# A change to a kernel

A Trainium2 kernel in Tile. Each change is traced through the code before it is run; then its result is given, and at the end why.

## The reference

~~~python
import jax, jax.numpy as jnp
from jax import lax
import numpy as np
D_MODEL = 2048
BATCH = 1
SEQ = 256
DEPTH = 1
CHUNK = 64
N_META = 16
D_MIX = D_MODEL
D_POOL = D_MIX // 2
POOL_WINDOWS = (2, 4, 8, 16)
N_POOL_GROUPS = len(POOL_WINDOWS)
POOL_GROUP = D_POOL // N_POOL_GROUPS
D_ATT = D_MIX - D_POOL
HEAD_DIM = 128
N_HEADS = D_ATT // HEAD_DIM
D_IN = D_POOL + 3 * D_ATT + N_HEADS
D_FF = ((8 * D_MODEL // 3 + 255) // 256) * 256
Q_BLOCK = 128
EPS = 1e-6
kernel_name = "hymba_pool_fox_macaron_block"
def rmsnorm(x, g):
    xf = x.astype(jnp.float32)
    y = xf * lax.rsqrt(jnp.mean(xf * xf, axis=-1, keepdims=True) + EPS)
    return (y * g.astype(jnp.float32)).astype(x.dtype)
def swiglu(x, w_gate, w_up, w_down):
    return (jax.nn.silu(x @ w_gate) * (x @ w_up)) @ w_down
def pool_mixer(p, pool_w, pool_scale):
    B, L, _ = p.shape
    pg = p.reshape(B, L, N_POOL_GROUPS, POOL_GROUP)
    c = jnp.cumsum(pg.astype(jnp.float32), axis=1)
    c = jnp.pad(c, ((0, 0), (1, 0), (0, 0), (0, 0)))
    win = jnp.array(POOL_WINDOWS, dtype=jnp.int32)
    end = jnp.arange(1, L + 1, dtype=jnp.int32)[:, None]
    start = jnp.maximum(end - win[None, :], 0)
    gidx = jnp.arange(N_POOL_GROUPS, dtype=jnp.int32)[None, :]
    window_sum = c[:, end, gidx] - c[:, start, gidx]
    count = (end - start).astype(jnp.float32)[None, :, :, None]
    pooled = (window_sum / count - pg.astype(jnp.float32)).astype(p.dtype)
    mixed = jnp.einsum('blgc,gcd->blgd', pooled, pool_w)
    return mixed.reshape(B, L, D_POOL) * pool_scale
def fox_attention(q, k, v, log_f):
    B, L, H, Dh = q.shape
    scale = 1.0 / np.sqrt(Dh).astype(np.float32)
    cum = jnp.cumsum(log_f, axis=-1)
    n_blocks = -(-L // Q_BLOCK)
    Lp = n_blocks * Q_BLOCK
    qp = jnp.pad(q, ((0, 0), (0, Lp - L), (0, 0), (0, 0)))
    cqp = jnp.pad(cum, ((0, 0), (0, 0), (0, Lp - L)))
    qb = qp.reshape(B, n_blocks, Q_BLOCK, H, Dh).transpose(1, 0, 2, 3, 4)
    cqb = cqp.reshape(B, H, n_blocks, Q_BLOCK).transpose(2, 0, 1, 3)
    kpos = jnp.arange(L, dtype=jnp.int32)
    def one_block(args):
        qi, cqi, bi = args
        qpos = bi * Q_BLOCK + jnp.arange(Q_BLOCK, dtype=jnp.int32)
        s = jnp.einsum('bqhd,bkhd->bhqk', qi, k).astype(jnp.float32) * scale
        s = s + (cqi[:, :, :, None] - cum[:, :, None, :])
        s = jnp.where(qpos[:, None] >= kpos[None, :], s, -jnp.inf)
        pr = jax.nn.softmax(s, axis=-1)
        return jnp.einsum('bhqk,bkhd->bqhd', pr.astype(v.dtype), v)
    out = lax.map(one_block, (qb, cqb, jnp.arange(n_blocks, dtype=jnp.int32)))
    out = out.transpose(1, 0, 2, 3, 4).reshape(B, Lp, H * Dh)
    return out[:, :L]
def setup_inputs(seed: int = 0) -> dict:
    key = jax.random.key(seed)
    ks = jax.random.split(key, 20)
    f32 = jnp.float32
    def nrm(k, shape, s):
        return jax.random.normal(k, shape, f32) * s
    def gain(k, shape):
        return 1.0 + 0.05 * jax.random.normal(k, shape, f32)
    return {
        "x": jax.random.normal(ks[0], (BATCH, SEQ, D_MODEL), f32),
        "meta_tokens": nrm(ks[1], (N_META, D_MODEL), 1.0),
        "ffn1_norm": gain(ks[2], (DEPTH, D_MODEL)),
        "ffn1_w_gate": nrm(ks[3], (DEPTH, D_MODEL, D_FF), D_MODEL ** -0.5),
        "ffn1_w_up": nrm(ks[4], (DEPTH, D_MODEL, D_FF), D_MODEL ** -0.5),
        "ffn1_w_down": nrm(ks[5], (DEPTH, D_FF, D_MODEL), D_FF ** -0.5),
        "mix_norm": gain(ks[6], (DEPTH, D_MODEL)),
        "w_in": nrm(ks[7], (DEPTH, D_MODEL, D_IN), D_MODEL ** -0.5),
        "b_forget": jax.random.uniform(ks[8], (DEPTH, N_HEADS), f32, minval=1.0, maxval=5.0),
        "q_norm": gain(ks[9], (DEPTH, HEAD_DIM)),
        "k_norm": gain(ks[10], (DEPTH, HEAD_DIM)),
        "pool_w": nrm(ks[11], (DEPTH, N_POOL_GROUPS, POOL_GROUP, POOL_GROUP), POOL_GROUP ** -0.5),
        "pool_scale": 1.0 + 0.1 * jax.random.normal(ks[12], (DEPTH, D_POOL), f32),
        "w_out": nrm(ks[13], (DEPTH, D_MIX, D_MODEL), D_MIX ** -0.5),
        "ffn2_norm": gain(ks[14], (DEPTH, D_MODEL)),
        "ffn2_w_gate": nrm(ks[15], (DEPTH, D_MODEL, D_FF), D_MODEL ** -0.5),
        "ffn2_w_up": nrm(ks[16], (DEPTH, D_MODEL, D_FF), D_MODEL ** -0.5),
        "ffn2_w_down": nrm(ks[17], (DEPTH, D_FF, D_MODEL), D_FF ** -0.5),
    }
def reference(x, meta_tokens, ffn1_norm, ffn1_w_gate, ffn1_w_up, ffn1_w_down, mix_norm, w_in,
              b_forget, q_norm, k_norm, pool_w, pool_scale, w_out, ffn2_norm, ffn2_w_gate,
              ffn2_w_up, ffn2_w_down):
    B = x.shape[0]
    meta = jnp.broadcast_to(meta_tokens[None].astype(x.dtype), (B, N_META, D_MODEL))
    h = jnp.concatenate([meta, x], axis=1)
    L = h.shape[1]
    for i in range(DEPTH):
        h = h + 0.5 * swiglu(rmsnorm(h, ffn1_norm[i]), ffn1_w_gate[i], ffn1_w_up[i], ffn1_w_down[i])
        u = rmsnorm(h, mix_norm[i])
        z = u @ w_in[i]
        o = D_POOL
        p = z[..., :o]
        q = z[..., o:o + D_ATT].reshape(B, L, N_HEADS, HEAD_DIM)
        k = z[..., o + D_ATT:o + 2 * D_ATT].reshape(B, L, N_HEADS, HEAD_DIM)
        v = z[..., o + 2 * D_ATT:o + 3 * D_ATT].reshape(B, L, N_HEADS, HEAD_DIM)
        f_logit = z[..., o + 3 * D_ATT:]
        pool_out = pool_mixer(p, pool_w[i], pool_scale[i])
        q = rmsnorm(q, q_norm[i])
        k = rmsnorm(k, k_norm[i])
        log_f = jax.nn.log_sigmoid(f_logit.astype(jnp.float32) + b_forget[i].astype(jnp.float32))
        att_out = fox_attention(q, k, v, log_f.transpose(0, 2, 1))
        mix = jnp.concatenate([pool_out, att_out.astype(pool_out.dtype)], axis=-1)
        h = h + mix @ w_out[i]
        h = h + 0.5 * swiglu(rmsnorm(h, ffn2_norm[i]), ffn2_w_gate[i], ffn2_w_up[i], ffn2_w_down[i])
    return h[:, N_META:]
_drawn_inputs = setup_inputs
def setup_inputs(seed=0):
    import zlib
    import numpy as np
    out = dict(_drawn_inputs(seed))
    spreads = {}
    factors = {'q_norm': 6.121, 'k_norm': 6.045, 'ffn2_norm': 3.357}
    for name, (base, spread) in spreads.items():
        noise = np.random.default_rng([zlib.crc32(name.encode()), seed]).standard_normal(out[name].shape)
        drawn = base * np.exp(spread * noise) if base else spread * noise
        out[name] = __import__('jax').numpy.asarray(drawn.astype(out[name].dtype))
    for name, factor in factors.items():
        out[name] = (out[name] * factor).astype(out[name].dtype)
    return out
~~~

## The kernel

This version passes the check below. Parts that the changes do not touch are left out, as marked.

~~~python
from contextlib import ExitStack
import concourse.bass as bass
import concourse.tile as tile
from concourse import mybir
from concourse._compat import with_exitstack
from concourse.masks import make_causal_mask, make_identity
F32 = mybir.dt.float32
F32R = mybir.dt.float32r
BF16 = mybir.dt.bfloat16
AF = mybir.ActivationFunctionType
ALU = mybir.AluOpType
P = 128
D = 2048
ND = D // P
FF = 5632
NF = FF // P
META = 16
SEQ = 256
L = META + SEQ
NH = 8
EPS = 1e-6
HALF = 8
KHALVES = ((0, HALF), (HALF, ND))
THIRDS = ((0, 16), (16, 32), (32, 44))
WINDOWS = (2, 4, 8, 16)
G1, GM, G2, GQ, GK, PSC, BF = 0, 16, 32, 48, 49, 50, 58
NPAR = 64
GLO = 32
@with_exitstack
def hymba_block(ctx: ExitStack, tc: tile.TileContext, t, out: bass.AP):
    nc = tc.nc
    const = ctx.enter_context(tc.tile_pool(name="const", bufs=1))
# ... lines 33 to 47 stand in the diff
    nc.vector.memset(zero, 0.0)
    zero = zero.bitcast(BF16)
    warm = ps_a("warm")
    for _ in range(9):
        nc.tensor.matmul(warm, zero[:, :P], zero[:, :512], start=True, stop=True)
    ones = tmp.tile([P, L], F32, tag="eb", name="one")[:, :P]
    nc.vector.memset(ones, 1.0)
    onesr = const.tile([P, P], F32R, tag="onesr", name="onesr")
    nc.vector.tensor_copy(onesr, ones)
    ident = const.tile([P, P], F32, tag="ident", name="ident")
    make_identity(nc, ident)
    identb = const.tile([P, P], BF16, tag="identb", name="identb")
    make_identity(nc, identb)
# ... lines 61 to 67 stand in the diff
        nc.sync.dma_start(
# ... lines 69 to 75 stand in the diff
            nc.vector.tensor_tensor(out=lo, in0=src, in1=hi.bitcast(F32), op=ALU.subtract)
        else:
            nc.scalar.activation(hi, src, AF.Copy, scale=scale)
            nc.vector.scalar_tensor_tensor(
                out=lo, in0=src, scalar=scale, in1=hi.bitcast(F32), op0=ALU.mult, op1=ALU.subtract
            )
        return x
    class Norm:
        def __init__(self, name, off):
            self.name, self.off, self.n, self.acc = name, off, L - off, None
            self.R = tmp1.tile([P, L], F32, tag="R", name=f"R_{name}")[:, : self.n]
        def add(self, i):
            sq = tmp.tile([P, L], F32, tag="sq", name=f"sq_{self.name}{i}")[:, : self.n]
            if self.acc is None:
                self.acc = tmp1.tile([P, L], F32, tag="acc", name=f"acc_{self.name}")[:, : self.n]
                nc.scalar.activation(self.acc, h[i][:, self.off :], AF.Square)
            else:
                nc.scalar.activation(sq, h[i][:, self.off :], AF.Square)
                nc.vector.tensor_add(self.acc, self.acc, sq)
        def finish(self):
            ps = ps_b(f"ps_{self.name}")[:, : self.n]
            nc.tensor.matmul(ps, onesr.bitcast(F32), self.acc, start=True, stop=True)
            v = tmp1.tile([P, L], F32, tag="nv", name=f"v_{self.name}")[:, : self.n]
            nc.vector.tensor_scalar(v, ps, 1.0 / D, EPS, op0=ALU.mult, op1=ALU.add)
            rsqrt(self.R, v, self.n, self.name)
    def rsqrt(out_, v, n, name):
        y = tmp1.tile([P, 2 * L], F32, tag="ry", name=f"ry_{name}")[:, :n]
        s = tmp1.tile([P, 2 * L], F32, tag="rs", name=f"rs_{name}")[:, :n]
        nc.scalar.activation(y, v, AF.Ln)
        nc.scalar.activation(y, y, AF.Exp, scale=-0.5)
        nc.vector.tensor_mul(s, y, y)
# ... lines 107 to 116 stand in the diff
        if n != SEQ or not apart:
            nc.tensor.matmul(ps[:, :n], wh, x[:, 0, :], start=first, stop=False)
            nc.tensor.matmul(ps[:, :n], wh, x[:, 1, :], start=False, stop=False)
            nc.tensor.matmul(ps[:, :n], wl, x[:, 0, :], start=False, stop=last)
            return
        if last:
            nc.tensor.matmul(ps[:, SEQ:], wl, x[:, 0, :], start=False, stop=False)
        nc.tensor.matmul(
            ps.rearrange("p (a n) -> p a n", a=2), wh, x, start=first, stop=last
        )
        if not last:
            nc.tensor.matmul(ps[:, SEQ:], wl, x[:, 0, :], start=False, stop=False)
    def halves(ps, n, apart):
        return [ps[:, :SEQ], ps[:, SEQ:]] if apart else [ps[:, :n]]
    def total(ps, n, name):
        if n != SEQ:
            return ps[:, :n]
        s = tmp.tile([P, L], F32, tag="pw", name=name)[:, :SEQ]
        nc.vector.tensor_reduce(
# ... lines 136 to 181 stand in the diff
        def gate_up(js, pieces, before):
            pss = {}
            def start():
                for j in js:
                    pss[j, 0], pss[j, 1] = ps_a(f"{name}g{j}"), ps_b(f"{name}u{j}")
            C(start)
            for k0, k1 in pieces:
                C(lambda k0=k0, k1=k1: before(k0, k1))
                for j in js:
                    for w in range(2):
                        def mul(whl, j=j, w=w, k0=k0, k1=k1):
                            for k in range(k0, k1):
                                mm3(pss[j, w], whl, x[k], k - k0, k == 0, k == ND - 1)
                        hf = k0 // HALF
                        W(wgu[j, w, hf, :, k0 - hf * HALF : k1 - hf * HALF, :], k1 - k0, mul)
            def evac():
                for j in js:
                    a = tmp.tile([P, L], F32, tag="ea", name=f"{name}a{j}")[:, :T]
                    b = tmp.tile([P, L], F32, tag="eb", name=f"{name}b{j}")[:, :T]
                    nc.vector.tensor_mul(a, total(pss[j, 0], T, f"{name}ta{j}"), norm.R)
                    nc.scalar.activation(a, a, AF.Silu)
                    nc.vector.tensor_mul(b, total(pss[j, 1], T, f"{name}tb{j}"), norm.R)
                    nc.vector.tensor_mul(b, b, a)
                    g[j] = split(b, T, f"g{j % 16}", name=f"{name}s{j}")
            return evac
        def down(d, third):
            f0, f1 = THIRDS[third]
            pss = {}
            apart = T == SEQ and (third, d) != (len(THIRDS) - 1, ND - 1)
            for s in range(f0, f1, HALF):
                nk = min(HALF, f1 - s)
                def mul(whl, s=s, nk=nk):
                    if s == f0:
                        pss[0] = ps_a(f"{name}d{third}_{d}")
                    for k in range(s, s + nk):
                        mm3(pss[0], whl, g[k], k - s, k == f0, k == f1 - 1, apart)
                W(wd[s // HALF, d, :, :nk, :], nk, mul)
            def evac():
                for part in halves(pss[0], T, apart):
                    nc.vector.scalar_tensor_tensor(
                        out=h[d][:, off:], in0=part, scalar=0.5, in1=h[d][:, off:],
                        op0=ALU.mult, op1=ALU.add,
                    )
                if third == len(THIRDS) - 1:
                    after(d)
            C(evac)
        for third, (f0, f1) in enumerate(THIRDS):
            held = []
            j = f0
            while j < f1:
# ... lines 232 to 238 left out
                if len(held) > 1 or j == 1:
                    C(norm.finish)
                for evac in held:
                    C(evac)
                held = []
            for d in range(ND):
                down(d, third)
    x1 = {}
    norm1 = Norm("n1", 0)
    def prep1(k0, k1):
        for k in range(k0, k1):
            x1[k] = split(h[k], L, f"x{k}", scale=par[:, G1 + k : G1 + k + 1], name=f"x1_{k}")
    def add1(k0, k1):
        for k in range(k0, k1):
            norm1.add(k)
    x2 = {}
    nm = {}
    def after1(d):
        if d == 0:
            nm["mix"] = Norm("nm", 0)
        nm["mix"].add(d)
        x2[d] = split(h[d], L, f"x{d}", scale=par[:, GM + d : GM + d + 1], name=f"x2_{d}")
    ffn("f1", t["wgu1"], t["wd1"], x1, norm1, 0, after1, (prep1, add1))
    cu = {}
    heads = [dict() for _ in range(NH)]
    mix = {}
    def in_tile(j, evac, off=0):
        pss = {}
        for hf in range(2):
            def mul(whl, hf=hf):
                if hf == 0:
                    pss[0] = ps_a(f"z{j}")
                for k in range(HALF):
                    kk = hf * HALF + k
                    mm3(pss[0], whl, x2[kk][:, :, off:], k, kk == 0, kk == ND - 1)
            W(t["win"][j, hf], HALF, mul)
        C(lambda: evac(total(pss[0], L - off, f"zt{j}")))
    def gates_tile(evac):
        pss = {}
        for hf in range(2):
            def mul(whl, hf=hf):
                if hf == 0:
                    pss[0] = ps_a("zf")
                for k in range(HALF):
                    kk = hf * HALF + k
                    for part in range(2):
                        nc.tensor.matmul(
# ... lines 286 to 292 stand in the diff
    p3 = tmp1.tile([P, SEQ], F32R, tag="p3", name="p3")
    def prepare():
        one = tmp.tile([P, L], F32, tag="sq", name="one2")
        nil = tmp.tile([P, L], F32, tag="sq", name="nil")
        nc.gpsimd.memset(one, 1.0)
        nc.gpsimd.memset(nil, 0.0)
        for pl in range(2):
            nc.scalar.copy(cu["k"][:, pl, :], one)
        for x in v3s + [p3]:
# ... lines 302 to 308 stand in the diff
        cu["q"][hd] = q
        for a, n in ((2, 0), (3, 1)):
            nc.gpsimd.dma_start(
                out=q[r + a : r + a + 1, :], in_=cu["c"][n][hd : hd + 1, META:]
            )
    def forget(ps):
        R = nm["mix"].R
        x, e, d, p = (
            tmp.tile([P, L], F32, tag=n, name=f"f_{n}")[:NH, :] for n in ("pz", "pz", "pm", "pm")
        )
        nc.scalar.copy(x, ps[GLO : GLO + NH, :])
        nc.vector.tensor_add(x, ps[:NH, :], x)
        nc.vector.tensor_mul(x, x, R[:NH, :])
        nc.vector.tensor_scalar_add(x, x, par[:NH, BF : BF + 1])
        nc.scalar.activation(e, x, AF.Abs)
        nc.scalar.activation(e, e, AF.Exp, scale=-1.0)
# ... lines 325 to 330 left out
        for c in (15, 13, 11, 9, 7, 5, 3):
            if c == 9:
                yield
            nc.vector.scalar_tensor_tensor(
                out=p, in0=p, scalar=1.0 / c, in1=d, op0=ALU.add, op1=ALU.mult
            )
        nc.vector.scalar_tensor_tensor(out=p, in0=p, scalar=1.0, in1=e, op0=ALU.add, op1=ALU.mult)
        yield
        nc.vector.tensor_scalar_min(x, x, 0.0)
        nc.vector.scalar_tensor_tensor(out=x, in0=p, scalar=-2.0, in1=x, op0=ALU.mult, op1=ALU.add)
        nc.vector.memset(p, 1.0)
        nc.vector.tensor_tensor_scan(
            out=d, data0=p, data1=x, initial=0.0, op0=ALU.mult, op1=ALU.add
        )
        yield
        c = [
            pool.tile([P, L], F32R, tag=tag, name=f"c{n}")[:NH, :]
            for n, (pool, tag) in enumerate(((tmp1, "cq0"), (tmp1, "cq1"), (tmp, "pr"), (tmp, "sq")))
        ]
        nc.scalar.copy(c[0], d)
        nc.vector.tensor_tensor(out=c[1], in0=d, in1=c[0].bitcast(F32), op=ALU.subtract)
        nc.scalar.activation(c[2], d, AF.Copy, scale=-1.0)
        nc.vector.scalar_tensor_tensor(
            out=c[3], in0=d, scalar=-1.0, in1=c[2].bitcast(F32), op0=ALU.mult, op1=ALU.subtract
# ... lines 355 to 360 left out
    def thrice(src, tag, lo, name):
        x = tmp.tile([P, 2, M3], F32R, tag=tag, name=name)[:, : src.shape[1], :]
        hi = [i for i in range(3) if i != lo]
# ... lines 364 to 370 left out
    def evac_kqv(hd, what):
        def f(ps):
            H = heads[hd]
            R = nm["mix"].R
            o = META if what == "q" else 0
            z = tmp.tile([P, L], F32, tag=f"z{what}", name=f"z{what}{hd}")[:, o:]
            nc.vector.tensor_mul(z, ps, R[:, o:])
            H[what] = z
            if what == "v":
                H["vm"] = thrice(z[:, None, :META], "vm", 1, f"vm{hd}")
            else:
                if "sq" not in H:
                    H["sq"] = tmp1.tile([P, 2 * L], F32, tag="nvkq", name=f"sqkq{hd}")
                part = slice(0, L) if what == "k" else slice(L, L + SEQ)
                nc.scalar.activation(H["sq"][:, part], z, AF.Square)
# ... lines 386 to 388 left out
    def st_sq(hd):
        H = heads[hd]
        n = L + SEQ
        sq = H["sq"][:, :n]
        sh, sl = (tmp1.tile([P, 2 * L], F32R, tag=f"sq{w}", name=f"sq{w}{hd}")[:, :n] for w in "hl")
# ... lines 394 to 396 left out
    def st_norm(hd):
        H = heads[hd]
# ... lines 399 to 423 left out
    def st_vt(hd):
        H = heads[hd]
        v = H["v"]
        vm = H["vm"]
        ps = ps_b(f"vt{hd}")
# ... lines 429 to 438 left out
    SW = P + META + L
    def st_qk(hd):
        H = heads[hd]
        ps = ps_b(f"s{hd}")
        for q0, q1, nk, s0 in QB:
# ... lines 444 to 452 left out
        pr = tmp.tile([P, SW], F32, tag="pr", name=f"pr{hd}")
        st = tmp.tile([P, 8], F32, tag="st", name=f"st{hd}")
        for b, (q0, q1, nk, s0) in enumerate(QB):
# ... lines 456 to 460 left out
        for b, (q0, q1, nk, s0) in enumerate(QB):
# ... lines 462 to 467 left out
    def st_pt(hd):
        H = heads[hd]
        pr = H["pr"]
# ... lines 471 to 483 left out
    def st_pv(hd):
        H = heads[hd]
        pt0, pt1 = H["pt"]
        vt0, vt1, v3 = H["vt"]
        ps = ps_b(f"o{hd}")[:, :SEQ]
        nc.tensor.matmul(ps, v3, p3, start=True, stop=False)
# ... lines 490 to 494 left out
    def evac_pool(c):
        def f(ps):
            R = nm["mix"].R
            w = WINDOWS[c // 2]
            off = META - w
            n = L - off
            p0 = tmp.tile([P, L], F32, tag="pz", name=f"pz{c}")[:, :n]
            nc.vector.tensor_mul(p0, ps, R[:, off:])
            s, step = p0, 1
            while step < w:
                s2 = tmp.tile([P, L], F32, tag="pw", name=f"pw{c}_{step}")[:, :n]
                a = 2 * step - 1
                nc.vector.tensor_add(s2[:, a:], s[:, a:], s[:, a - step : n - step])
                s, step = s2, 2 * step
            m = tmp.tile([P, SEQ], F32, tag="pm", name=f"pm{c}")
            nc.vector.scalar_tensor_tensor(
                out=m, in0=s[:, w:], scalar=1.0 / w, in1=p0[:, w:], op0=ALU.mult, op1=ALU.subtract
            )
            pooled[c] = split(m, SEQ, f"pl{c % 4}", name=f"pl{c}")
        return f
    def pool_mix(half):
        def mul(whl):
            for gi in range(2):
                gr = 2 * half + gi
                for dt in range(2):
                    ps = ps_b(f"pmx{gr}_{dt}")
                    for ct in range(2):
                        mm3(ps, whl, pooled[2 * gr + ct], gi * 4 + ct * 2 + dt, ct == 0, ct == 1, apart=False)
                    d = 2 * gr + dt
                    mix[d] = split(ps[:, :SEQ], SEQ, f"g{d}", scale=par[:, PSC + d : PSC + d + 1], name=f"mix{d}")
        return mul
    at = {}
    def later(slot, fn, *a):
        at.setdefault(slot, []).append(lambda: fn(*a))
    for hd in range(NH):
# ... lines 530 to 538 left out
    def gates_evac(ps):
        nm["mix"].finish()
        cu["steps"] = forget(ps)
        next(cu["steps"])
    gates_tile(gates_evac)
    order = []
    for hd in range(NH):
        order += [(16 + hd, evac_kqv(hd, "k")), (8 + hd, evac_kqv(hd, "q")), (24 + hd, evac_kqv(hd, "v"))]
    order += [(c, evac_pool(c)) for c in range(6)]
    tail = [(c, evac_pool(c)) for c in (6, 7)]
    def first_token(j):
        return META - WINDOWS[j // 2] if j < 8 else META if j < 16 else 0
    for n, (j, ev) in enumerate(order):
        in_tile(j, ev, first_token(j))
        if n == 1:
            C(prepare)
        if n < 4:
            C(lambda: next(cu["steps"], None))
        for fn in at.get(n, ()):
            C(fn)
    W(t["pw"][0], HALF, pool_mix(0))
    for j, ev in tail:
        in_tile(j, ev, first_token(j))
    for s in sorted(at):
# ... lines 563 to 570 stand in the diff
                wps[d] = ps_a(f"wo{d}")
            for k in range(HALF):
# ... lines 573 to 588 stand in the diff
    out_half(1, 0)
    out_half(0, 1)
    out_evac(0)
    out_half(1, 1)
    out_evac(1)
    for d in range(2, ND):
# ... lines 595 to 610 stand in the diff
    return w.reshape(k // P // HALF, HALF, P, n // P, P).transpose(3, 0, 2, 1, 4)
def kernel(**inputs):
    import numpy as np
    import concourse.bacc as bacc
    from concourse.bass_utils import run_bass_kernel_spmd
    f = {k: np.asarray(v) for k, v in inputs.items()}
# ... lines 617 to 628 stand in the diff
    arrays["win"] = _tiles(win)
    arrays["wout"] = _tiles(f["w_out"][0])[:, ::-1]
    pw = f["pool_w"][0].reshape(2, 2, 2, P, 2, P)
    arrays["pw"] = pw.transpose(0, 3, 1, 2, 4, 5).reshape(2, P, HALF, P)
    par = np.zeros((P, NPAR), np.float32)
    for c, n in ((G1, "ffn1_norm"), (GM, "mix_norm"), (G2, "ffn2_norm")):
        par[:, c : c + ND] = f[n][0].reshape(ND, P).T
    par[:, GQ] = f["q_norm"][0]
    par[:, GK] = f["k_norm"][0]
    par[:, PSC : PSC + 8] = f["pool_scale"][0].reshape(8, P).T
    par[:NH, BF] = f["b_forget"][0]
    arrays["par"] = par
    nc = bacc.Bacc("TRN2", target_bir_lowering=False, num_devices=1)
    ins, t = {}, {}
    for n, a in arrays.items():
# ... lines 644 to 652 stand in the diff
~~~

## The check

Each version is built for the chip and then run in the instruction-level simulator with its race detector on. The run must end, and the outputs must be finite and agree with the reference within bounds. A version can fail by a data race, a semaphore race, a deadlock, NaN or inf, wrong values, a read of memory that it has not written, or a refusal by the build. The simulator fills memory that was never written with NaN and refuses most reads of bytes that still belong to an earlier tile. Tile gives a tile its slot at its first write; tiles of one tag take their slots in the order in which the code first writes them, while other ready work may be reordered; a deadlock over slots is found when the kernel is built.

## Change 1, to the kernel above

~~~diff
--- before.py
+++ after.py
@@ -33,15 +33,25 @@
     rawp = ctx.enter_context(tc.tile_pool(name="rawp", bufs=6))
     hip = ctx.enter_context(tc.tile_pool(name="hip", bufs=4))
     lop = ctx.enter_context(tc.tile_pool(name="lop", bufs=4))
-    actp = ctx.enter_context(tc.tile_pool(name="actp", bufs=1))
-    tmp = ctx.enter_context(tc.tile_pool(name="tmp", bufs=2))
-    tmp1 = ctx.enter_context(tc.tile_pool(name="tmp1", bufs=1))
-    psa = ctx.enter_context(tc.tile_pool(name="psa", bufs=4, space=bass.MemoryType.PSUM))
-    psb = ctx.enter_context(tc.tile_pool(name="psb", bufs=4, space=bass.MemoryType.PSUM))
+    hsp = ctx.enter_context(tc.tile_pool(name="hsp", bufs=1, side="right"))
+    first_x, first_g, first_t = (ctx.enter_context(ExitStack()) for _ in range(3))
+    xp = first_x.enter_context(tc.tile_pool(name="xp", bufs=1, side="right"))
+    gp = first_g.enter_context(tc.tile_pool(name="gp", bufs=1))
+    tmp = first_t.enter_context(tc.tile_pool(name="tmp", bufs=2))
+    tmp1 = first_t.enter_context(tc.tile_pool(name="tmp1", bufs=1))
+    psa = first_t.enter_context(tc.tile_pool(name="psa", bufs=4, space=bass.MemoryType.PSUM))
+    psb = first_t.enter_context(tc.tile_pool(name="psb", bufs=4, space=bass.MemoryType.PSUM))
+    later_pools = {}
+    def late_pool(key, **kw):
+        later_pools[key] = ctx.enter_context(
+            tc.tile_pool(name=key, reuse_waits="tile", **kw)
+        )
+    def ps_q(name):
+        return later_pools["psq"].tile([P, 512], F32, tag="q", name=name)
     def ps_a(name):
-        return psa.tile([P, 512], F32, tag="a", name=name)
+        return ps_q(name) if "psq" in later_pools else psa.tile([P, 512], F32, tag="a", name=name)
     def ps_b(name):
-        return psb.tile([P, 512], F32, tag="b", name=name)
+        return ps_q(name) if "psq" in later_pools else psb.tile([P, 512], F32, tag="b", name=name)
     par = const.tile([P, NPAR], F32, tag="par", name="par")
     nc.sync.dma_start(out=par, in_=t["par"])
     zero = tmp.tile([P, L], F32, tag="ea", name="zero")
@@ -61,7 +71,7 @@
     maskb = const.tile([P, P], BF16, tag="maskb", name="maskb")
     make_causal_mask(nc, maskb, mask_val=-1e30)
     nc.scalar.preload_act_table_set("natural_log_exp_and_others")
-    hs = [const.tile([P, 4, L], F32, tag=f"h{q}", name=f"h{q}") for q in range(4)]
+    hs = [hsp.tile([P, 4, L], F32, tag=f"h{q}", name=f"h{q}") for q in range(4)]
     h = [hs[k // 4][:, k % 4, :] for k in range(ND)]
     FIRST = ((0, 2), (2, 4), (4, 6), (6, 8), (8, 12), (12, 16))
     def load_h(k0, k1):
@@ -69,7 +79,7 @@
             out=hs[k0 // 4][:, k0 % 4 : k0 % 4 + k1 - k0, :], in_=t["h0"][:, k0:k1, :]
         )
     def split(src, n, tag, scale=None, name=""):
-        x = actp.tile([P, 2, L], F32R, tag=tag, name=name)[:, :, :n]
+        x = (xp if tag[0] == "x" else gp).tile([P, 2, L], F32R, tag=tag, name=name)[:, :, :n]
         hi, lo = x[:, 0, :], x[:, 1, :]
         if scale is None:
             nc.scalar.copy(hi, src)
@@ -107,10 +117,10 @@
         nc.vector.scalar_tensor_tensor(out=s, in0=s, scalar=-0.5, in1=v, op0=ALU.mult, op1=ALU.mult)
         nc.vector.scalar_tensor_tensor(out=out_, in0=s, scalar=1.5, in1=y, op0=ALU.add, op1=ALU.mult)
     items = []
-    def W(src, nk, fn, gates=False):
-        items.append(("w", src, nk, fn, gates))
+    def W(src, nk, fn, split=None, ahead=2):
+        items.append(("w", src, nk, fn, split or split_w, ahead))
     def C(fn):
-        items.append(("c", None, 0, fn, False))
+        items.append(("c", None, 0, fn, None, 0))
     def mm3(ps, whl, x, k, first, last, apart=True):
         wh, wl = whl[0][:, k, :], whl[1][:, k, :]
         n = x.shape[-1]
@@ -136,46 +146,53 @@
             out=s, in_=ps.rearrange("p (a n) -> p n a", a=2), axis=mybir.AxisListType.X, op=ALU.add
         )
         return s
+    def split_w(raw, name):
+        nk = raw.shape[1]
+        hi = hip.tile([P, HALF, P], F32R, tag="hi", name=f"hi{name}")[:, :nk, :]
+        nc.scalar.copy(hi, raw)
+        lo = lop.tile([P, HALF, P], F32R, tag="lo", name=f"lo{name}")[:, :nk, :]
+        nc.vector.tensor_tensor(out=lo, in0=raw, in1=hi.bitcast(F32), op=ALU.subtract)
+        return hi, lo
+    def split_gates(raw, name):
+        hi = hip.tile([P, HALF, P], F32R, tag="hi", name=f"hi{name}")
+        nc.scalar.copy(hi, raw)
+        src, dst = raw[:, :, GLO : GLO + NH], hi[:, :, GLO : GLO + NH]
+        nc.vector.tensor_tensor(out=dst, in0=src, in1=dst.bitcast(F32), op=ALU.subtract)
+        return hi, None
     def run(items):
-        DMA_AHEAD, SPLIT_AHEAD = 5, 2
+        DMA_AHEAD = 5
         ws = [i for i, it in enumerate(items) if it[0] == "w"]
+        loads, count = [], 0
+        for i in ws:
+            count += items[i][1] is not None
+            loads.append(count)
         raws, splits = {}, {}
         st = {"d": 0, "s": 0}
         def do_dma():
             n = st["d"]
-            _, src, nk, _, _ = items[ws[n]]
+            _, src, nk, _, _, _ = items[ws[n]]
             if n % 4 == 0 and n < 4 * len(FIRST):
                 load_h(*FIRST[n // 4])
-            raw = rawp.tile([P, HALF, P], F32, tag="raw", name=f"raw{n}")[:, :nk, :]
-            nc.sync.dma_start(out=raw, in_=src)
-            raws[n] = raw
+            if src is not None:
+                raw = rawp.tile([P, HALF, P], F32, tag="raw", name=f"raw{n}")[:, :nk, :]
+                nc.sync.dma_start(out=raw, in_=src)
+                raws[n] = raw
             st["d"] += 1
         def do_split():
             n = st["s"]
-            _, _, nk, _, gates = items[ws[n]]
-            raw = raws.pop(n)
-            hi = hip.tile([P, HALF, P], F32R, tag="hi", name=f"hi{n}")[:, :nk, :]
-            nc.scalar.copy(hi, raw)
-            if gates:
-                lo = None
-                src, dst = raw[:, :, GLO : GLO + NH], hi[:, :, GLO : GLO + NH]
-                nc.vector.tensor_tensor(out=dst, in0=src, in1=dst.bitcast(F32), op=ALU.subtract)
-            else:
-                lo = lop.tile([P, HALF, P], F32R, tag="lo", name=f"lo{n}")[:, :nk, :]
-                nc.vector.tensor_tensor(out=lo, in0=raw, in1=hi.bitcast(F32), op=ALU.subtract)
-            splits[n] = (hi, lo)
+            splits[n] = items[ws[n]][4](raws.pop(n, None), n)
             st["s"] += 1
         n = 0
-        for kind, _, _, fn, _ in items:
-            while st["d"] < min(n + 1 + DMA_AHEAD, len(ws)):
+        for kind, _, _, fn, _, ahead in items:
+            while st["d"] < len(ws) and loads[st["d"]] - loads[n] <= DMA_AHEAD:
                 do_dma()
             if kind == "c":
                 fn()
                 continue
-            while st["s"] < min(n + 1 + SPLIT_AHEAD, len(ws)):
+            while st["s"] < min(n + 1 + ahead, len(ws)):
                 do_split()
             fn(splits.pop(n))
-            n += 1
+            n = min(n + 1, len(ws) - 1)
     def ffn(name, wgu, wd, x, norm, off, after, first=()):
         T = L - off
         g = {}
@@ -286,7 +303,7 @@
                             pss[0][:, :L], whl[0][:, k, :], x2[kk][:, part, :],
                             start=kk + part == 0, stop=kk == ND - 1 and part == 1,
                         )
-            W(t["win"][32, hf], HALF, mul, gates=True)
+            W(t["win"][32, hf], HALF, mul, split_gates)
         C(lambda: evac(pss[0][:, :L]))
     cu["k"] = tmp1.tile([P, 2, L], F32R, tag="cuk", name="cuk")
     v3s = [tmp1.tile([P, P], F32R, tag=f"v3_{i}", name=f"v3_{i}") for i in range(2)]
@@ -302,7 +319,7 @@
             nc.scalar.copy(x, nil[:, : x.shape[-1]])
     def st_cuq(hd):
         r = 32 * (hd % 4)
-        q = actp.tile([P, 2, L], F32R, tag=f"g{NH + hd}", name=f"cuq{hd}")[:, 0, :SEQ]
+        q = gp.tile([P, 2, L], F32R, tag=f"g{NH + hd}", name=f"cuq{hd}")[:, 0, :SEQ]
         one = onesr.bitcast(F32)[:, :1]
         nc.scalar.activation(q, one.to_broadcast([P, SEQ]), AF.Copy, scale=0.0)
         nc.scalar.copy(q[r : r + 2, :], one[r : r + 2, :].to_broadcast([2, SEQ]))
@@ -563,8 +580,46 @@
         if s >= len(order):
             for fn in at[s]:
                 C(fn)
-    x3 = {}
+    def kinds(n):
+        return ["S" if i in (2, 4, 6) and i < n - 1 else "P" for i in range(n)]
+    def operands(src, kind, base, ext, name):
+        m = 4 if kind == "S" else 2
+        b = base.rearrange("p s (a n) -> p s a n", a=4)
+        nc.scalar.copy(b[:, 0], src)
+        nc.vector.tensor_tensor(out=b[:, 1], in0=src, in1=b[:, 0].bitcast(F32), op=ALU.subtract)
+        s = later_pools["x3p"].tile([P, 4, P], F32, tag="t2", name=f"s{name}")[:, :m, :]
+        if kind == "S":
+            nc.vector.tensor_sub(s[:, :2], src[:, :2], src[:, 1:4:2])
+            nc.vector.tensor_sub(s[:, 2], src[:, 0], s[:, 1])
+            nc.vector.tensor_sub(s[:, 3], src[:, 2], s[:, 2])
+        else:
+            nc.vector.tensor_sub(s, src[:, 0:4:2], src[:, 1:4:2])
+        nc.scalar.copy(ext[:, 0], s)
+        nc.vector.tensor_tensor(out=ext[:, 1], in0=s, in1=ext[:, 0].bitcast(F32), op=ALU.subtract)
+    class Side:
+        def __init__(self, pool, key, n):
+            self.pool, self.key, self.kinds = pool, key, kinds(n)
+            self.base, self.ext = {}, {}
+        def alloc(self, u, name):
+            pool = later_pools[self.pool]
+            m = 4 if self.kinds[u] == "S" else 2
+            self.base[u] = pool.tile([P, 2, 4 * P], F32R, tag=f"{self.key}b{u}", name=f"{name}b{u}")
+            self.ext[u] = pool.tile([P, 2, m, P], F32R, tag=f"{self.key}e{u}", name=f"{name}e{u}")
+        def block(self, u, which):
+            where = {"A11": 0, "A21": 1, "A12": 2, "A22": 3}
+            if which in where:
+                x = self.base[u].rearrange("p s (a n) -> p s a n", a=4)[:, :, where[which]]
+            else:
+                x = self.ext[u][:, :, {"W3": 0, "W1": 1, "W2": 2, "W4": 3, "D1": 0, "D2": 1}[which]]
+            return x[:, 0], x[:, 1]
     wps = {}
+    def swap():
+        first_x.close()
+        first_t.close()
+        late_pool("x3p", bufs=1, side="right")
+        late_pool("psq", bufs=8, space=bass.MemoryType.PSUM)
+    C(swap)
+    side3 = Side("x3p", "x", ND // 2)
     def out_half(d, hf):
         def mul(whl):
             if hf == 0:
@@ -573,16 +628,29 @@
                 src = mix[NH + k] if hf == 0 else mix[k]
                 mm3(wps[d], whl, src, k, hf == 0 and k == 0, hf == 1 and k == HALF - 1)
         W(t["wout"][d, hf], HALF, mul)
+    f2n = {}
     def out_evac(d):
         def f():
+            x3p = later_pools["x3p"]
             for part in halves(wps[d], SEQ, True):
                 nc.vector.tensor_add(h[d][:, META:], part, h[d][:, META:])
             if d == 0:
-                nm["f2"] = Norm("n2", META)
-            nm["f2"].add(d)
-            x3[d] = split(
-                h[d][:, META:], SEQ, f"x{d}", scale=par[:, G2 + d : G2 + d + 1], name=f"x3_{d}"
+                f2n["acc"] = x3p.tile([P, SEQ], F32, tag="acc2", name="acc_n2")
+                nc.scalar.activation(f2n["acc"], h[d][:, META:], AF.Square)
+            else:
+                sq = x3p.tile([P, SEQ], F32, tag="sq2", name=f"sq_n2{d}")
+                nc.scalar.activation(sq, h[d][:, META:], AF.Square)
+                nc.vector.tensor_add(f2n["acc"], f2n["acc"], sq)
+            u = d // 2
+            if d % 2 == 0:
+                f2n["a"] = x3p.tile([P, 4, P], F32, tag="t1", name=f"a3_{u}")
+                side3.alloc(u, "x3")
+            nc.scalar.activation(
+                f2n["a"][:, d % 2 * 2 : d % 2 * 2 + 2, :].rearrange("p a n -> p (a n)"),
+                h[d][:, META:], AF.Copy, scale=par[:, G2 + d : G2 + d + 1],
             )
+            if d % 2 == 1:
+                operands(f2n["a"], side3.kinds[u], side3.base[u], side3.ext[u], f"3_{u}")
         C(f)
     out_half(0, 0)
     W(t["pw"][1], HALF, pool_mix(1))
@@ -595,16 +663,218 @@
         out_half(d, 0)
         out_half(d, 1)
         out_evac(d)
-    class Late:
-        @property
-        def R(self):
-            return nm["f2"].R
-        def finish(self):
-            nm["f2"].finish()
-    def after2(d):
-        eng = nc.gpsimd if d < ND - 2 else nc.sync
-        eng.dma_start(out=out[d], in_=h[d][:, META:])
-    ffn("f2", t["wgu2"], t["wd2"], x3, Late(), META, after2)
+    def swap2():
+        first_g.close()
+        late_pool("f2", bufs=1)
+    C(swap2)
+    NB = 512
+    rt = const.tile([P, 8], F32, tag="rt", name="rt")
+    def finish2():
+        f2 = later_pools["f2"]
+        v, y, s = (f2.tile([P, 2], F32, tag=f"n{i}", name=f"n2_{i}") for i in range(3))
+        for i in range(2):
+            ps = ps_q(f"ps_n2{i}")[:, :2]
+            nc.tensor.matmul(
+                ps, f2n["acc"][:, i * P : (i + 1) * P], onesr.bitcast(F32)[:, :2], start=True, stop=True
+            )
+            nc.vector.tensor_scalar(v[:, i : i + 1], ps[:, :1], 1.0 / D, EPS, op0=ALU.mult, op1=ALU.add)
+        nc.scalar.activation(y, v, AF.Ln)
+        nc.scalar.activation(y, y, AF.Exp, scale=-0.5)
+        nc.vector.tensor_mul(s, y, y)
+        nc.vector.scalar_tensor_tensor(out=s, in0=s, scalar=-0.5, in1=v, op0=ALU.mult, op1=ALU.mult)
+        nc.vector.scalar_tensor_tensor(out=rt[:, :2], in0=s, scalar=1.5, in1=y, op0=ALU.add, op1=ALU.mult)
+        nc.vector.tensor_scalar_mul(rt[:, 2:4], rt[:, :2], 0.5)
+    PLAN = {"P": ((2, "A11", 0, 0), (4, "A21", 0, 0), (5, "A21", 0, 1), (3, "D1", 0, 1),
+                  (2, "A12", 1, 0), (4, "A22", 1, 0), (5, "A22", 1, 1), (3, "D2", 1, 1)),
+            "S": ((1, "A11", 0, 0), (2, "A12", 1, 0), (3, "W4", 1, 1), (5, "W1", 2, 0),
+                  (7, "W3", 2, 1), (6, "W2", 3, 0), (4, "A22", 3, 1))}
+    def halfcols(x):
+        return x.rearrange("p a n -> p (a n)").rearrange("p (m c) -> p m c", m=2)
+    def group(name, side, src, evac, between):
+        Q = {}
+        units = side.kinds
+        seq = [(u, n) for u, kd in enumerate(units) for n in range(len(PLAN[kd]))]
+        ends = {}
+        for u, n in seq:
+            q = PLAN[units[u]][n][0]
+            ends.setdefault(q, [(u, n), None])[1] = (u, n)
+        def product(u, n, hl):
+            q, a, _, m = PLAN[units[u]][n]
+            first, last = (ends[q][i] == (u, n) for i in range(2))
+            if first:
+                Q[q] = ps_q(f"{name}q{q}")
+            ah, al = side.block(u, a)
+            bh, bl = (x[:, m, :] for x in hl)
+            nc.tensor.matmul(Q[q], ah, bh, start=first, stop=False)
+            nc.tensor.matmul(Q[q], ah, bl, start=False, stop=False)
+            nc.tensor.matmul(Q[q], al, bh, start=False, stop=last)
+            if last and q in evac:
+                evac[q](Q)
+        for u, kd in enumerate(units):
+            raw = {}
+            def first_block(r, n, raw=raw):
+                raw[0] = halfcols(r)
+                hi, lo = (
+                    later_pools["f2"].tile([P, 1, NB], F32R, tag=f"b{i}", name=f"{name}b{i}_{n}") for i in range(2)
+                )
+                nc.scalar.copy(hi[:, 0], raw[0][:, 0])
+                nc.vector.tensor_tensor(
+                    out=lo[:, 0], in0=raw[0][:, 0], in1=hi[:, 0].bitcast(F32), op=ALU.subtract
+                )
+                return hi, lo
+            def sums(r, n, raw=raw, i=0):
+                def tile_(k):
+                    return later_pools["f2"].tile([P, HALF, P], F32, tag=f"T{k}", name=f"{name}T{k}_{n}")
+                if i == 0:
+                    raw[1] = halfcols(r)
+                    raw["T0"] = tile_(0)
+                    T = halfcols(raw["T0"])
+                    nc.vector.tensor_add(T[:, 0], raw[0][:, 0], raw[0][:, 1])
+                    nc.vector.tensor_add(T[:, 1], raw[0][:, 1], raw[1][:, 1])
+                    return split_w(r, n)
+                if i == 1:
+                    raw["T1"] = tile_(1)
+                    T = halfcols(raw["T1"])
+                    nc.vector.tensor_add(T[:, 0], halfcols(raw["T0"])[:, 1], raw[0][:, 0])
+                    nc.vector.tensor_add(T[:, 1], T[:, 0], raw[1][:, 0])
+                    return split_w(raw["T0"], n)
+                return split_w(raw["T1"], n)
+            steps = range(2) if kd == "P" else range(4)
+            for st in steps:
+                def mul(whl, u=u, kd=kd, st=st):
+                    hl = [x if x.shape[1] == 1 else halfcols(x) for x in whl]
+                    for n, pr in enumerate(PLAN[kd]):
+                        if pr[2] == st:
+                            product(u, n, hl)
+                split = None
+                if kd == "S":
+                    split = first_block if st == 0 else (
+                        lambda r, n, f=sums, i=st - 1: f(r, n, i=i)
+                    )
+                W(src(u, st) if st < 2 else None, HALF, mul, split, ahead=3)
+            for fn in between.get(u, ()):
+                C(fn)
+    def ht(d, i):
+        return hs[d].rearrange("p a n -> p (a n)")[:, i * NB : (i + 1) * NB]
+    def turn(d):
+        def f():
+            for i in range(2):
+                ps = f2n[d, i] = ps_q(f"turn{d}_{i}")
+                for k in range(4):
+                    nc.tensor.transpose(
+                        ps[:, k * P : (k + 1) * P], hs[d][:, k, META + i * P : META + (i + 1) * P], ident
+                    )
+            for i in range(2):
+                nc.scalar.copy(ht(d, i), f2n[d, i])
+        return f
+    def f2t(shape, tag, name, pool="f2"):
+        return later_pools[pool].tile(shape, F32, tag=tag, name=name)
+    def gate_up_evac(j, store):
+        E = {}
+        def after1(Q):
+            for i in range(2):
+                store[i] = f2t([P, NB], f"a{i}", f"ga{j}_{i}")
+            nc.scalar.copy(store[0], Q[1])
+        def after6(Q):
+            E["u"] = f2t([P, NB], "t1", f"gu{j}", "x3p")
+            E["v"] = f2t([P, NB], "t2", f"gv{j}", "x3p")
+            nc.vector.tensor_sub(E["u"], Q[6], store[0])
+            nc.vector.tensor_sub(E["v"], E["u"], Q[7])
+        def gate(i, a, b, op):
+            nc.vector.tensor_tensor(out=store[i], in0=a, in1=b, op=op)
+            nc.scalar.activation(store[i], store[i], AF.Silu, scale=rt[:, i : i + 1])
+        def up(i, c):
+            nc.vector.scalar_tensor_tensor(
+                out=store[i], in0=c, scalar=rt[:, 2 + i : 3 + i], in1=store[i], op0=ALU.mult, op1=ALU.mult
+            )
+        def after2(Q):
+            gate(0, Q[2], store[0], ALU.add)
+        def after4(Q):
+            gate(1, Q[4], E["v"], ALU.subtract)
+        def after5(Q):
+            nc.vector.tensor_add(E["v"], E["v"], Q[5])
+            nc.vector.tensor_add(E["u"], E["u"], Q[5])
+            up(1, E["v"])
+        def after3(Q):
+            nc.vector.tensor_add(E["u"], E["u"], Q[3])
+            up(0, E["u"])
+        return {1: after1, 6: after6, 2: after2, 4: after4, 5: after5, 3: after3}
+    def down_evac(m, done):
+        E = {}
+        a, b = 2 * m, 2 * m + 1
+        def add(d, i, x, op=ALU.add):
+            nc.vector.tensor_tensor(out=ht(d, i), in0=ht(d, i), in1=x, op=op)
+        def after1(Q):
+            E["u"] = f2t([P, NB], "t2", f"du{m}", "x3p")
+            nc.scalar.copy(E["u"], Q[1])
+            add(a, 0, E["u"])
+        def after6(Q):
+            nc.vector.tensor_sub(E["u"], Q[6], E["u"])
+            add(b, 0, E["u"])
+            nc.vector.tensor_sub(E["u"], E["u"], Q[7])
+            add(a, 1, E["u"], ALU.subtract)
+            add(b, 1, E["u"])
+        def after2(Q):
+            add(a, 0, Q[2])
+            done(a, 0)
+        def after4(Q):
+            add(a, 1, Q[4])
+            done(a, 1)
+        def after5(Q):
+            add(b, 1, Q[5])
+            done(b, 1)
+            add(b, 0, Q[5])
+        def after3(Q):
+            add(b, 0, Q[3])
+            done(b, 0)
+        return {1: after1, 6: after6, 2: after2, 4: after4, 5: after5, 3: after3}
+    def tokens_off(side, u, i, store):
+        def f():
+            ps = ps_q(f"gt{side.key}{u}")
+            for k in range(2):
+                for tk in range(2):
+                    c = (2 * i + k) * P
+                    nc.tensor.transpose(
+                        ps[:, (2 * k + tk) * P : (2 * k + tk + 1) * P], store[tk][:, c : c + P], ident
+                    )
+            side.alloc(u, "g")
+            a = f2t([P, 4, P], "t1", f"ga{u}", "x3p")
+            nc.scalar.copy(a.rearrange("p a n -> p (a n)"), ps)
+            operands(a, side.kinds[u], side.base[u], side.ext[u], f"g{u}")
+        return f
+    def f2_stage():
+        waiting = []
+        first = True
+        j0 = 0
+        for third, nj in enumerate((4, 4, 3)):
+            side = Side("f2", "g", 2 * nj)
+            for j in range(j0, j0 + nj):
+                between = {}
+                if first:
+                    between[0] = [finish2]
+                    first = False
+                elif j <= 4:
+                    between[1] = [turn(j - 1)]
+                for i, fn in enumerate(waiting):
+                    between.setdefault(2 + i, []).append(fn)
+                store = {}
+                group(
+                    f"f2_{j}", side3, lambda u, k, j=j: t["wgu2"][j, u, k],
+                    gate_up_evac(j, store), between,
+                )
+                waiting = [tokens_off(side, 2 * (j - j0) + i, i, store) for i in range(2)]
+            for m in range(2):
+                between = {2 + i: [fn] for i, fn in enumerate(waiting)}
+                waiting = []
+                def done(d, i, third=third):
+                    if third == 2:
+                        nc.sync.dma_start(out=out[i, :, d * NB : (d + 1) * NB], in_=ht(d, i))
+                group(
+                    f"d2_{third}{m}", side, lambda u, k, m=m, j0=j0: t["wd2"][m, 2 * j0 + u, k],
+                    down_evac(m, done), between,
+                )
+            j0 += nj
+    f2_stage()
     run(items)
 def _tiles(w):
     k, n = w.shape
@@ -617,12 +887,15 @@
     arrays = {}
     h0 = np.concatenate([f["meta_tokens"], f["x"][0]], axis=0)
     arrays["h0"] = h0.T.reshape(ND, P, L).transpose(1, 0, 2)
-    for i, n in ((1, "ffn1"), (2, "ffn2")):
-        gu = [_tiles(f[f"{n}_w_{w}"][0]) for w in ("gate", "up")]
-        arrays[f"wgu{i}"] = np.stack(gu, axis=1)
-        wd = f[f"{n}_w_down"][0]
-        wd = np.concatenate([wd, np.zeros((4 * P, D), wd.dtype)], axis=0)
-        arrays[f"wd{i}"] = wd.reshape(6, HALF, P, ND, P).transpose(0, 3, 2, 1, 4)
+    gu = [_tiles(f[f"ffn1_w_{w}"][0]) for w in ("gate", "up")]
+    arrays["wgu1"] = np.stack(gu, axis=1)
+    wd = f["ffn1_w_down"][0]
+    wd = np.concatenate([wd, np.zeros((4 * P, D), wd.dtype)], axis=0)
+    arrays["wd1"] = wd.reshape(6, HALF, P, ND, P).transpose(0, 3, 2, 1, 4)
+    gu = [f[f"ffn2_w_{w}"][0].reshape(ND // 2, 2, P, FF // 512, 512) for w in ("gate", "up")]
+    arrays["wgu2"] = np.stack(gu, axis=4).transpose(3, 0, 1, 2, 4, 5).reshape(FF // 512, ND // 2, 2, P, HALF, P)
+    wd = f["ffn2_w_down"][0].reshape(NF // 2, 2, P, 2, 1024)
+    arrays["wd2"] = wd.transpose(3, 0, 1, 2, 4).reshape(2, NF // 2, 2, P, HALF, P)
     win = f["w_in"][0]
     wf, z = win[:, -NH:], np.zeros((D, GLO - NH), win.dtype)
     win = np.concatenate([win, z, wf, np.zeros((D, P - GLO - NH), win.dtype)], axis=1)
@@ -644,9 +917,9 @@
         a = np.ascontiguousarray(a)
         ins[f"in_{n}"] = a
         t[n] = nc.dram_tensor(f"in_{n}", a.shape, F32, kind="ExternalInput").ap()
-    out = nc.dram_tensor("out_0", (ND, P, SEQ), F32, kind="ExternalOutput").ap()
+    out = nc.dram_tensor("out_0", (2, P, D), F32, kind="ExternalOutput").ap()
     with tile.TileContext(nc) as tc:
         hymba_block(tc, t, out)
     r = run_bass_kernel_spmd(nc, [ins], core_ids=[0])
     o = r.results[0]["out_0"]
-    return np.ascontiguousarray(o.reshape(D, SEQ).T)[None]
+    return np.ascontiguousarray(o.reshape(SEQ, D))[None]
~~~

### Trace

1. The hunks in order.
 - Pools: `actp` becomes `xp` (right) and `gp`, and `hs` moves to `hsp` (right). `tmp`, `tmp1`, `psa` and `psb` go into `first_t`. `x3p`, `psq` and `f2` are opened later.
 - `split` picks `xp` or `gp` by tag.
 - `W`/`run`: a split function per item, `ahead`, items with no load, and `loads` counts.
 - `gates_tile` and `st_cuq` are renamed to match.
 - New `operands` and `Side` (tags `xb/xe`, `gb/ge`), and `swap` before `out_half`.
 - `out_evac` fills `a3`, `acc2`, `sq2`.
 - The second FFN is replaced by `finish2`, `PLAN`, `group`, `turn`, the evacuations, `tokens_off` and `f2_stage`.
 - Host layouts of `wgu2`, `wd2`, and the output as (2, P, D).

2. Pool stacks. Left: const, rawp, hip, lop, gp, tmp, tmp1. Right: hsp, xp. `swap` closes xp, then psb, psa, tmp1, tmp. `swap2` closes gp, which is then top of the left side. Does anything after `swap` still use `tmp`? `out_evac` uses `halves`, not `total`, and `pool_mix(1)` calls `split` with tags `g{d}`, which is in `gp` and still open. The pooled tags `pl*` are also in `gp`. Where the attention `mix` tiles live stands in left-out lines.

3. Space after `swap2`, bytes per partition.
 - hs: 4 x 4352 = 17408. 
 - raw/hi/lo: 14 x 4096 = 57344. 
 - x3p: bases 8 x 4096 = 32768; ext 3 x 4096 + 5 x 2048 = 22528; acc2, sq2, t1, t2 = 6144; total 61440. 
 - f2: 55296 for the g side, b0/b1 4096, T0/T1 8192, a0/a1 4096, n0..n2 96; total 71776. 
 - const: 256 + 512 + 512 + 256 + 256 + 32 + 32 = 1856.
 Sum 209824, against about 208 KiB, the usable size the Trainium skill's SBUF page gives. This stage fits by about 3,000 bytes.

4. PSUM. `psq` has 8 banks. A group holds q2, q4, q5, q3 from unit 0 and q1, q7, q6 from unit 2: seven. `finish2` adds two while four are live; `turn` adds two while four are live; `tokens_off` adds one at a time after unit 2, making eight. Evacuations of the preceding group wait for nothing in the new group, so a bank always comes free. No cycle shows.

5. Does a raw slot get reused before its last reader? Take an S unit with loads m and m+1. At st0, `ahead=3` splits items n to n+3, so `first_block` and all three `sums` calls run before that `mul`. Load m+6 (the same slot of six) is issued only when `loads[n]` reaches m+1, at st1. All reads of `raw[0]` precede it in code, and Tile makes the load wait. `raw[1]` lasts to m+7. hi and lo have four slots for at most four outstanding splits. `first_block` in unit 2 is item 4 of its group, split at item 1 or later, when `f2` exists. This closes.

6. Algebra. `operands` gives W3 = A11-A21, W1 = A21-A22, W2 = A11-A21+A22, W4 = A12-W2. The sums are T0 = (B11+B12, B12+B22), and T1 = (B11+B12+B22, that + B21 ), since its second half adds `raw[1][:, 0]`. 
 - C11 = Q1+Q2. 
 - C21 = Q4-(Q6-Q1-Q7): the S part reduces to A22·B21 + A21·B11. 
 - C22 = Q6-Q1-Q7+Q5 reduces to A21·B12 + A22·B22. 
 - C12 = Q6-Q1+Q5+Q3 reduces to A11·B12 + A12·B22. 
 For P units, Q5+Q3 = A11·B12+A12·B22 as well. The evacuations follow these signs in both `gate_up_evac` and `down_evac`.

7. Accumulation flags. With eight units, q1, q7, q6 end in unit 6 and q2, q4, q5, q3 in unit 7, so `after6` finds Q7 complete. Each q has its own bank, and only its first matmul has start, which meets the PSUM page's rule of the Trainium skill for a group.

8. t1/t2 (one slot each) are used by `tokens_off` after units 2 and 3, and by the evacuations at the last S unit (6, or 4 in the down groups of the last third). They do not overlap. Down units 6 and 7 (or 4 and 5) are produced after units 2 and 3, before their reads.

9. Host layouts: `wgu2` is (11, 8, 2, P, 2, 512) and its two halves are gate and up. `wd2` is (2, 22, 2, P, 1024), index `2 * j0 + u`. Both agree with the blocks. The factor 0.5 enters through `rt[:, 2:4]`.

10. The residual. `hs[d]` is feature-major until `turn(d)` transposes it, then token-major as seen by `ht(d, i)`. Is every `turn` before the first `ht` add? The schedule is `if first: between[0] = [finish2]`, `elif j <= 4: between[1] = [turn(j - 1)]`.
 - third 0, j = 0: finish2. j = 1: turn(0). j = 2: turn(1). j = 3: turn(2).
 - third 0, down m = 0: adds into ht(0), ht(1), both turned.
 - third 0, down m = 1: a = 2, b = 3. `after6` does `add(b, 0, E["u"])` and `add(b, 1, E["u"])`, and `after5` and `after3` add Q5 and Q3 to ht(3, .).
 - third 1, j = 4: turn(3).

11. Does another line turn `hs[3]` earlier? The `between` of the down groups holds only `waiting`, that is `tokens_off`. `out_evac` does not transpose. So ht(3, 0) and ht(3, 1) are columns 0 to 1023 of a feature-major [P, 4, 272] tile when the first third's down product lands. Partition = token values are added to partition = feature bytes. `turn(3)` then transposes that mixture, reading columns 16 to 271 of each 272-wide row.

12. Size of the error. The first third covers ff rows 0 to 2047 of 5632, with `ffn2_norm` scaled by 3.357. Output features 1536 to 2047 receive that contribution at scrambled places and miss it at the right ones. Nothing is unwritten: `load_h` fills hs[3] wholly, so values stay finite. Tile orders these accesses through the one tile, so no race arises from it.

13. Weighing: space, banks, raw reuse and algebra close. The order of `turn(3)` is certain on every schedule, since it is a true dependency chain in code order. The forecast is finite but wrong outputs in the last quarter of the features.

Verdict before the run: it gives wrong values (chance of passing: 4 in 100).

### Result

The version gave wrong values.

~~~text
output 0 (1, 256, 2048): relative error 3.960e-01 (under 2e-2 is asked for); farthest at (0, 145, 1586): -5.840339660644531 for 8.263821601867676
~~~

## Trying a fix

Steps 10 and 11 found it. Feature 1586 at token 145 lies in `ht(3, 1)`, the quarter to which `group("d2_01")` adds before `turn(3)` at j = 4. A repair must place all four `turn` calls within j = 0 to 3, where unit 1 leaves spare banks.

~~~diff
--- before.py
+++ after.py
@@ -854,6 +854,6 @@
                     between[0] = [finish2]
                     first = False
-                elif j <= 4:
-                    between[1] = [turn(j - 1)]
+                if j < 4:
+                    between[1] = [turn(j)]
                 for i, fn in enumerate(waiting):
                     between.setdefault(2 + i, []).append(fn)
~~~

Each `hs[d]` now turns in group j = d, so `turn(3)` precedes both down groups of the first third. The new point is j = 0, where `finish2` and `turn(0)` take two banks each beside four live products: eight of eight. All four temporary banks are released by their own reads before q1, q7 and q6 need them. `out_evac` has finished with every `hs` tile, and no SBUF space is added. The algebra recounts correctly, so a second fault seems unlikely. Chance of passing: 93 in 100.

The patched version passed the check.

The pass confirms that turning blocks 0 to 3 in groups 0 to 3 restores the values, and that the added turn in group 0 builds; the patched version was not run on a chip. It cures the fault and gives up no part of the change. "A repair must place all four" is too strict: `turn(2)` and `turn(3)` could also stand after unit 0 or 1 of the first down group, m = 0.

## Why change 1 failed

The rule comes from the code: each `turn(d)` must precede the first addition into `ht(d, i)`, since `ht` only views `hs[d]` by flat columns and converts nothing. Before the change, the residual stayed feature-major to the end and the down products were added in that layout, so no such order was needed. Waits on the tile keep program order; a chip running the failing order would compute the same wrong sums.

The trace in hindsight. Steps 10 and 11 decided it and hold. The recounts agree but for a small slip in the space: 209824 bytes after `swap2` with about 3,000 left, seven banks per group plus two more where four are live, the product signs, and ff rows 0 to 2047 in the first third.

Step 2 left the place of the attention `mix` tiles to left-out lines, and the trace took the closing of pools under `reuse_waits="tile"` on trust. The patched version keeps those lines, so for the check the result settles both, along with space, banks, raw reuse and the algebra. It says nothing of a chip.

To carry over. When a change converts a buffer's layout in place during a loop and later code accumulates in the new layout, list each block's conversion against its first accumulation over every trip, especially where the conversion index lags the loop by one and crosses into the next outer trip.
